# A change to a kernel

A Trainium2 kernel in raw Bass. Each change is traced through the code before it is run; then its result is given, and at the end why.

## The inputs

From the reference program:

~~~python
D_MODEL = 2048
BATCH = 1
SEQ = 256
DEPTH = 1
CHUNK = 64
MIX_WIDTH = D_MODEL
GLA_HEADS = 4
GLA_DV = MIX_WIDTH // 2 // GLA_HEADS
GLA_DK = GLA_DV // 2
GLA_GATE_RANK = 16
GLA_TAU = 16.0
RET_HEADS = 4
RET_DV = MIX_WIDTH // 2 // RET_HEADS
RET_DK = RET_DV
ROPE_BASE = 10000.0
PEER_HEADS = 8
PEER_NKEYS = 128
PEER_N = PEER_NKEYS * PEER_NKEYS
PEER_QDIM = 256
PEER_TOPK = 16
PEER_TOKEN_BLOCK = 128
LN_EPS = 1e-5
DEEPNORM_ALPHA = (2 * DEPTH) ** 0.25
DEEPNORM_BETA = (8 * DEPTH) ** -0.25
PROJ_SIZES = (GLA_HEADS * GLA_DK, GLA_HEADS * GLA_DK, GLA_HEADS * GLA_DV, GLA_HEADS * GLA_DV, GLA_GATE_RANK,
              RET_HEADS * RET_DK, RET_HEADS * RET_DK, RET_HEADS * RET_DV, RET_HEADS * RET_DV)
PROJ_COLS = sum(PROJ_SIZES)
VALUE_SLOTS = (2, 7)
kernel_name = "hybrid_gla_retention_peer_block"
_drawn_inputs = setup_inputs
def setup_inputs(seed: int = 0) -> dict:
    key = jax.random.key(seed)
    ks = jax.random.split(key, 16)
    f32 = jnp.float32
    def nrm(k, shape, scale):
        return jax.random.normal(k, shape, f32) * scale
    col_scale = jnp.concatenate([jnp.full((n,), DEEPNORM_BETA if i in VALUE_SLOTS else 1.0, f32)
                                 for i, n in enumerate(PROJ_SIZES)])
    return {
        "x": nrm(ks[0], (BATCH, SEQ, D_MODEL), 1.0),
        "w_in": nrm(ks[1], (DEPTH, D_MODEL, PROJ_COLS), D_MODEL ** -0.5) * col_scale,
        "w_gla_gate_up": nrm(ks[2], (DEPTH, GLA_GATE_RANK, GLA_HEADS * GLA_DK), GLA_GATE_RANK ** -0.5),
        "b_gla_gate": nrm(ks[3], (DEPTH, GLA_HEADS * GLA_DK), 0.1),
        "gla_norm_g": 1.0 + nrm(ks[4], (DEPTH, GLA_HEADS * GLA_DV), 0.02),
        "ret_norm_g": 1.0 + nrm(ks[5], (DEPTH, RET_HEADS * RET_DV), 0.02),
        "w_out": nrm(ks[6], (DEPTH, MIX_WIDTH, D_MODEL), MIX_WIDTH ** -0.5 * DEEPNORM_BETA),
        "ln1_g": 1.0 + nrm(ks[7], (DEPTH, D_MODEL), 0.02),
        "ln1_b": nrm(ks[8], (DEPTH, D_MODEL), 0.02),
        "w_peer_q": nrm(ks[9], (DEPTH, D_MODEL, PEER_HEADS * PEER_QDIM), D_MODEL ** -0.5),
        "peer_subkeys": nrm(ks[10], (DEPTH, PEER_HEADS, 2, PEER_NKEYS, PEER_QDIM // 2), (PEER_QDIM // 2) ** -0.5),
        "peer_u": nrm(ks[11], (DEPTH, PEER_N, D_MODEL), D_MODEL ** -0.5),
        "peer_v": nrm(ks[12], (DEPTH, PEER_N, D_MODEL), DEEPNORM_BETA),
        "ln2_g": 1.0 + nrm(ks[13], (DEPTH, D_MODEL), 0.02),
        "ln2_b": nrm(ks[14], (DEPTH, D_MODEL), 0.02),
    }
def setup_inputs(seed=0):
    import zlib
    import numpy as np
    out = dict(_drawn_inputs(seed))
    spreads = {}
    factors = {'gla_norm_g': 3.24, 'ret_norm_g': 3.302, 'ln2_g': 2.781, 'ln2_b': 2.788}
    for name, (base, spread) in spreads.items():
        noise = np.random.default_rng([zlib.crc32(name.encode()), seed]).standard_normal(out[name].shape)
        drawn = base * np.exp(spread * noise) if base else spread * noise
        out[name] = jnp.asarray(drawn.astype(out[name].dtype))
    for name, factor in factors.items():
        out[name] = (out[name] * factor).astype(out[name].dtype)
    return out
~~~

## The kernel

This version passes the check below. Parts that the changes do not touch are left out, as marked.

~~~python
import numpy as np
from contextlib import ExitStack
import concourse.bass as bass
from concourse import mybir
F32 = mybir.dt.float32
F32R = mybir.dt.float32r
U32 = mybir.dt.uint32
ALU = mybir.AluOpType
ACT = mybir.ActivationFunctionType
AX = mybir.AxisListType
P = 128
T, D = 256, 2048
TT, KT = T // P, D // P
CH = 64
NCH = T // CH
GH, GDK, GDV = 4, 128, 256
RH, RDK, RDV = 4, 256, 256
RANK = 16
PH, NK, TOPK = 8, 128, 16
COL = 512
EPS = 1e-5
ALPHA = 2 ** 0.25
LOW = -3.0e38
GQ, GV, GLR = 0, 1024, 3072
RQ, RV = GLR + RANK, GLR + RANK + 2048
A_END, B_END, O_END, Q_END = 6, 14, 18, 22
LEVELS = 6
SLOT = (0, 2, 1)
LOG_GAMMA = np.log(1.0 - 2.0 ** (-5.0 - np.arange(RH, dtype=np.float32))).astype(np.float32)
CHUNK_DECAY = np.exp(LOG_GAMMA * CH).astype(np.float32)
KEEP = {"ident": P, "iota": P, "iota16": TOPK}
MIX = {"cos": T, "sin": T, "scan": T, "masks": (LEVELS + 1) * P, "dintra": RH * P, "qdec": RH * T, "kdec": RH}
def constants():
    c = {}
    c["ident"] = np.eye(P, dtype=np.float32)
    c["iota"] = np.broadcast_to(np.arange(P, dtype=np.float32), (P, P))
    c["iota16"] = np.broadcast_to(np.arange(TOPK, dtype=np.float32), (P, TOPK))
    half = RDK // 2
    inv = np.float32(10000.0) ** (-np.arange(half, dtype=np.float32) / np.float32(half))
    ang = np.arange(T, dtype=np.float32)[None, :] * inv.astype(np.float32)[:, None]
    c["cos"], c["sin"] = np.cos(ang), np.sin(ang)
    t = np.arange(T)
    c["scan"] = np.broadcast_to((t % CH != 0).astype(np.float32), (P, T))
    m, n = np.meshgrid(np.arange(P), np.arange(P), indexing="ij")
    masks = [(m // (CH >> l) == n // (CH >> l)) & (m // (CH >> (l + 1)) != n // (CH >> (l + 1))) for l in range(LEVELS)]
    c["masks"] = np.concatenate([*masks, m == n], axis=1)
    same = m // CH == n // CH
    scale = np.float32(RDK ** -0.5)
    c["dintra"] = np.concatenate([np.where(same, np.exp(g * np.abs(m - n).astype(np.float32)), 0) * scale for g in LOG_GAMMA], axis=1)
    i = (t % CH).astype(np.float32)
    c["qdec"] = np.concatenate([np.broadcast_to(np.exp(g * (i + 1)), (P, T)) for g in LOG_GAMMA], axis=1)
    c["kdec"] = np.stack([np.exp(g * (CH - 1 - i[:P])) * scale for g in LOG_GAMMA], axis=1)
    pack = lambda names: np.ascontiguousarray(np.concatenate([c[k].astype(np.float32) for k in names], axis=1))
    return pack(KEEP), pack(MIX)
def build(nc, x, w_in, w_up, b_gate, gla_g, ret_g, w_out, ln1_g, ln1_b, w_q, subkeys, peer_u, peer_v,
          ln2_g, ln2_b, keep_c, mix_c, out):
    ctx = ExitStack()
    with ctx:
        sem = lambda name: ctx.enter_context(nc.semaphore(name))
        base = -(-nc.sbuf_base // 64) * 64
        K = 1024
        def at(name, off, shape, dt=F32):
            return nc.alloc_sbuf_tensor_at(name, shape, dt, offset=base + off)
        BIG, HT, WRK, CST = 0, 128 * K, 160 * K, 200 * K
        act_w = at("act_w", BIG, [P, P, T])
        xT_hi, xT_lo = at("xT_hi", HT, [P, KT, T], F32R), at("xT_lo", HT + 16 * K, [P, KT, T], F32R)
# ... lines 67 to 80 left out
        small = at("small", CST + 5 * K, [P, 256])
        keepc = at("keepc", CST, [P, sum(KEEP.values())])
        HL = BIG + 32 * K
# ... lines 84 to 100 left out
        scores = at("scores", BIG + 80 * K, [P, TT, 2 * PH, NK])
        scores2 = at("scores2", BIG, [P, TT, 2 * PH, NK])
        cand = at("cand", BIG + 16 * K, [P, TT * PH, TOPK * TOPK])
        cand2 = at("cand2", BIG + 32 * K, [P, TT * PH, TOPK * TOPK])
        pick = at("pick", BIG + 48 * K, [P, TT * PH * TOPK, TOPK])
        vals = at("vals", BIG + 112 * K, [P, TT, 2 * PH, TOPK])
        idx_u = at("idx_u", BIG + 114 * K, [P, TT, 2 * PH, TOPK], U32)
        idx_f = at("idx_f", BIG + 116 * K, [P, TT, PH, 2, TOPK])
        tops = at("tops", BIG + 118 * K, [P, TT * PH, TOPK])
        sel_u = at("sel_u", BIG + 119 * K, [P, TT * PH, TOPK], U32)
        sel_ab = at("sel_ab", BIG + 120 * K, [P, 2, TT * PH, TOPK], U32)
        sel_f = at("sel_f", BIG + 122 * K, [P, 2, TT * PH, TOPK])
        ijg = at("ijg", BIG + 124 * K, [P, 3, TT, P])
        ijgT = at("ijgT", CST + 2 * K, [P, 3, T])
        u_raw = at("u_raw", WRK, [P, 2, 4 * COL])
        u_t = at("u_t", WRK + 16 * K, [P, 2, 8 * P])
        u_hi = at("u_hi", WRK + 24 * K, [P, 2, 8 * P], F32R)
        u_lo = at("u_lo", WRK + 32 * K, [P, 2, 8 * P], F32R)
        hot_j = at("hot_j", WRK, [P, 2, 4, P])
        hot_i = at("hot_i", WRK + 4 * K, [P, 2, 4, P])
# ... lines 121 to 128 left out
        h1_dram = nc.dram_tensor("h1_dram", [T, D], F32, kind="Internal").ap()
        def cols(tensor, table, name):
            off = 0
            for k, n in table.items():
                if k == name:
                    return tensor[:, off:off + n]
                off += n
        ident = cols(keepc, KEEP, "ident")
        iota = cols(keepc, KEEP, "iota")
        iota16 = cols(keepc, KEEP, "iota16")
# ... lines 139 to 142 left out
        rstd = small[:, 136:152]
# ... lines 144 to 146 left out
        gmax = small[:, 200:216]
        wup_sb = wup[0:RANK, :]
        glrT = at("glrT", CST + 2 * K, [P, T])
        ps = ctx.enter_context(nc.psum_tensor("ps", [P, 8, 512], F32))
        def bank(i, n=1):
            return ps[:, i:i + n, :].rearrange("p a b -> p (a b)")
# ... lines 153 to 165 left out
        sk_in, sk_mm, sk_sb, score_mm, score_sb = (sem(n) for n in ("sk_in", "sk_mm", "sk_sb", "score_mm", "score_sb"))
        soft_d, soft_e, ijg_done, ijg_mm, ijg_sb = (sem(n) for n in ("soft_d", "soft_e", "ijg_done", "ijg_mm", "ijg_sb"))
        u_in = [sem("u_in0"), sem("u_in1")]
        uhalf_free, uhi_done, ulo_done, uparts_free, uacc_free = (
            sem(n) for n in ("uhalf_free", "uhi_done", "ulo_done", "uparts_free", "uacc_free"))
        hot_done, spread_mm, spread_free = sem("hot_done"), sem("spread_mm"), sem("spread_free")
# ... lines 172 to 178 left out
        u_rows = peer_u[0].rearrange("(i b l) (q d) -> i q l b d", b=4, l=32, q=4)
        v_rows = peer_v[0].rearrange("(i j) d -> i j d", j=P)
        def raw_count(g):
            return 16 * (g + 1) if not isinstance(g, int) or g < O_END else 16 * O_END + 64 * (g + 1 - O_END)
        block = ctx.enter_context(nc.Block())
        @block.sync
        def _(sp):
# ... lines 186 to 193 left out
            def load(g, w, col):
                for kq in range(4):
                    sp.wait_ge(raw_free, 4 * g + kq + 1)
                    sp.dma_start(raw[:, kq, :].rearrange("p (k n) -> p k n", k=4),
                                 w_rows(w, kq)[:, :, bass.ds(col, COL)]).then_inc(raw_in[kq], 16)
# ... lines 199 to 227 left out
            sp.sem_inc(uhalf_free, 4)
            sp.wait_ge(h1_out, 16)
            sp.wait_ge(tr_lo, 24)
            with sp.Fori(0, P // 2) as ii:
                for s in range(2):
                    sp.wait_ge(uhalf_free, ii * 4 + 2 * s + 2)
                    for q in range(4):
                        sp.dma_start(u_raw[32 * q:32 * q + 32, s, :].rearrange("p (b d) -> p b d", b=4),
                                     u_rows[bass.ds(ii * 2 + s, 1), q].rearrange("i l b d -> l (i b) d")).then_inc(u_in[s], 16)
            sp.sem_inc(vraw_free, 4)
            sp.wait_ge(uparts_free, 2 + 2 * P)
# ... lines 239 to 250 left out
        def act_transposed(act, use):
            for c in range(KT // 2):
                q = use * 8 + c
                act.wait_ge(tr_done, q + 1)
                act.activation(xT_hi[:, 2 * c:2 * c + 2, :].rearrange("p a b -> p (a b)"), bank(4 + c % 4), ACT.Copy).then_inc(tr_hi, 1)
        def silu_sb_of(s):
            return silu_sb[:, :, s * K:(s + 1) * K]
        @block.scalar
        def _(act):
# ... lines 260 to 264 left out
            def hi_step(g, kq):
                act.wait_ge(raw_in[kq], raw_count(g))
                act.wait_ge(parts_free, 4 * g + kq + 1)
                act.activation(w_hi[:, kq % 2, :], raw[:, kq, :], ACT.Copy).then_inc(hi_done, 1)
            def evac_n(g, par, dst, tile):
                act.wait_ge(parts_free, 2 + 4 * (g + 1))
                act.activation(dst[:, bass.ds(tile, 4), :], bank(2 * par, 2).rearrange("p (a b) -> p a b", a=4), ACT.Copy).then_inc(acc_free, 1)
            def evac_t(g, par, col):
                act.wait_ge(parts_free, 2 + 4 * (g + 1))
                act.activation(proj_t[:, :, bass.ds(col, COL)], ps[:, 2 * par:2 * par + 2, :], ACT.Copy).then_inc(acc_free, 1)
            def group_n(g, par, dst, g0, evac=True):
                for kq in range(4):
                    hi_step(g, kq)
                    if kq == 0 and evac:
                        evac_n(g - 1, 1 - par, dst, 4 * (g - 1 - g0))
            def group_t(g, par, evac=True):
                for kq in range(4):
                    hi_step(g, kq)
                    if kq == 0 and evac:
                        evac_t(g - 1, 1 - par, (g - 1 - A_END) * COL)
# ... lines 285 to 340 left out
            for a in range(TT):
                act.wait_ge(score_mm, a + 1)
                act.activation(scores[:, a].rearrange("p a b -> p (a b)"), bank(4 * a, 4), ACT.Copy).then_inc(score_sb, 1)
            act.wait_ge(soft_d, 1)
            act.activation(tops[:], tops[:], ACT.Exp).then_inc(soft_e, 1)
            act.wait_ge(ijg_mm, 1)
            act.activation(ijgT[:].rearrange("p a b -> p (a b)"), bank(0, 2)[:, 0:3 * T], ACT.Copy).then_inc(ijg_sb, 1)
            def gelu(i, par):
                act.wait_ge(uparts_free, 2 * i + 4)
                act.activation(act_w[:, bass.ds(i, 1), :].rearrange("p a t -> p (a t)"), bank(par)[:, 0:T], ACT.Gelu).then_inc(uacc_free, 1)
            def u_tile(i, par, evac=True):
                for f in range(2):
                    act.wait_ge(uhalf_free, 4 + 2 * i + f + 1)
                    act.wait_ge(uparts_free, 2 * i + f + 1)
                    act.activation(u_hi[:, f, :], u_t[:, f, :], ACT.Copy).then_inc(uhi_done, 1)
                    if f == 0 and evac:
                        gelu(i - 1, 1 - par)
            u_tile(0, 0, evac=False)
            u_tile(1, 1)
            with act.Fori(1, P // 2) as ii:
                for s in range(2):
                    u_tile(ii * 2 + s, s)
            gelu(P - 1, 1)
            act.wait_ge(spread_free, 2 + T // 4)
# ... lines 365 to 397 left out
        def _(dve):
# ... lines 399 to 402 left out
            def lo_step(g, kq):
                dve.wait_ge(hi_done, 4 * g + kq + 1)
                dve.tensor_tensor(w_lo[:, kq % 2, :], raw[:, kq, :], w_hi[:, kq % 2, :].bitcast(F32), ALU.subtract).then_inc(raw_free, 1)
# ... lines 406 to 559 left out
            for a in range(TT):
                dve.wait_ge(score_sb, a + 1)
                for r in range(2 * PH):
                    dve.max(vals[:, a, r, 0:8], scores[:, a, r, :])
            dve.drain()
            for a in range(TT):
                for r in range(2 * PH):
                    dve.max_index(idx_u[:, a, r, 0:8], vals[:, a, r, 0:8], scores[:, a, r, :])
                    dve.match_replace(scores2[:, a, r, :], vals[:, a, r, 0:8], scores[:, a, r, :], LOW)
            dve.drain()
            for a in range(TT):
                for r in range(2 * PH):
                    dve.max(vals[:, a, r, 8:16], scores2[:, a, r, :])
            dve.drain()
            for a in range(TT):
                for r in range(2 * PH):
                    dve.max_index(idx_u[:, a, r, 8:16], vals[:, a, r, 8:16], scores2[:, a, r, :])
            for a in range(TT):
                v = vals[:, a].rearrange("p (h s) k -> p h s k", s=2)
                for h in range(PH):
                    dve.tensor_tensor(cand[:, a * PH + h, :].rearrange("p (a b) -> p a b", a=TOPK),
                                      v[:, h, 0, :].unsqueeze(2).to_broadcast([P, TOPK, TOPK]),
                                      v[:, h, 1, :].unsqueeze(1).to_broadcast([P, TOPK, TOPK]), ALU.add)
            dve.drain()
            dve.tensor_copy(idx_f[:].rearrange("p a h s k -> p (a h s k)"), idx_u[:].rearrange("p a r k -> p (a r k)"))
            for n in range(TT * PH):
                dve.max(tops[:, n, 0:8], cand[:, n, :])
            dve.drain()
            for n in range(TT * PH):
                dve.max_index(sel_u[:, n, 0:8], tops[:, n, 0:8], cand[:, n, :])
                dve.match_replace(cand2[:, n, :], tops[:, n, 0:8], cand[:, n, :], LOW)
            dve.drain()
            for n in range(TT * PH):
                dve.max(tops[:, n, 8:16], cand2[:, n, :])
            dve.drain()
            for n in range(TT * PH):
                dve.max_index(sel_u[:, n, 8:16], tops[:, n, 8:16], cand2[:, n, :])
            dve.tensor_copy(gmax[:], tops[:, :, 0])
            dve.drain()
            dve.tensor_tensor(tops[:], tops[:], gmax[:].unsqueeze(2).to_broadcast([P, TT * PH, TOPK]), ALU.subtract).then_inc(soft_d, 1)
            dve.tensor_scalar(sel_ab[:, 0], sel_u[:], 4, None, ALU.logical_shift_right)
            dve.tensor_scalar(sel_ab[:, 1], sel_u[:], 15, None, ALU.bitwise_and)
            dve.drain()
            dve.tensor_copy(sel_f[:], sel_ab[:])
            dve.drain()
            for s in range(2):
                if s:
                    dve.drain()
                dve.tensor_tensor(pick[:], sel_f[:, s].rearrange("p n k -> p (n k)").unsqueeze(2).to_broadcast([P, TT * P, TOPK]),
                                  iota16.unsqueeze(1).to_broadcast([P, TT * P, TOPK]), ALU.is_equal)
                dve.drain()
                for n in range(TT * PH):
                    p4 = pick[:, n * TOPK:(n + 1) * TOPK, :]
                    dve.tensor_tensor(p4, p4, idx_f[:, n // PH, n % PH, s, :].unsqueeze(1).to_broadcast([P, TOPK, TOPK]), ALU.mult)
                dve.drain()
                dve.tensor_reduce(ijg[:, s].rearrange("p a k -> p (a k)"), pick[:], AX.X, ALU.add)
            dve.wait_ge(soft_e, 1)
            dve.tensor_reduce(gmax[:], tops[:], AX.X, ALU.add)
            dve.drain()
            dve.reciprocal(rstd[:], gmax[:])
            dve.drain()
            dve.tensor_tensor(ijg[:, 2].rearrange("p a (h k) -> p (a h) k", k=TOPK), tops[:],
                              rstd[:].unsqueeze(2).to_broadcast([P, TT * PH, TOPK]), ALU.mult).then_inc(ijg_done, 1)
            def u_transpose(ii, s, f):
                if f == 0:
                    dve.wait_ge(u_in[s], ii * 64 + 64)
                if not (isinstance(ii, int) and 2 * s + f < 2):
                    dve.wait_ge(ulo_done, ii * 4 + 2 * s + f - 1)
                src = u_raw[:, s, :].rearrange("p (b f l) -> p b f l", b=4, l=32)[:, :, 8 * f:8 * f + 8, :]
                dst = u_t[:, f, :].rearrange("p (f b l) -> p b f l", f=8, b=4)
                for b in range(4):
                    ins = dve.transpose(dst[:, b], src[:, b])
                ins.then_inc(uhalf_free, 1)
            def u_low(half, f):
                dve.wait_ge(uhi_done, half + 1)
                ins = dve.tensor_tensor(u_lo[:, f, :], u_t[:, f, :], u_hi[:, f, :].bitcast(F32), ALU.subtract)
                ins.then_inc(ulo_done, 1)
            def u_tile(ii, s, first=False):
                for f in range(2):
                    u_transpose(ii, s, f)
                    if not (first and f == 0):
                        u_low(ii * 4 + 2 * s + f - 1, 1 - f)
            u_tile(0, 0, first=True)
            u_tile(0, 1)
            with dve.Fori(1, P // 2) as ii:
                for s in range(2):
                    u_tile(ii, s)
            u_low(2 * P - 1, 1)
            dve.wait_ge(ijg_sb, 1)
            dve.wait_ge(uacc_free, 2 + P)
            grid = act_w[:].rearrange("p i t -> p t i")
            def hot(tg, r):
                dve.wait_ge(spread_mm, 2 * tg + r + 1)
                for k in range(4):
                    t = bass.ds(tg * 8 + (4 * r + k), 1)
                    dve.tensor_scalar(hot_j[:, r, k, :], iota, ijgT[:, 1, t], None, ALU.is_equal)
                    ins = dve.tensor_scalar(hot_i[:, r, k, :], iota, ijgT[:, 0, t], ijgT[:, 2, t], ALU.is_equal, ALU.mult)
                ins.then_inc(hot_done, 1)
            def spread(tg, r, q):
                dve.wait_ge(spread_mm, 2 + q + 1)
                g4 = grid[:, bass.ds(tg, 4), :]
                dve.tensor_tensor(g4, g4, bank(2 + r).rearrange("p (t i) -> p t i", t=4), ALU.mult).then_inc(spread_free, 1)
            dve.sem_inc(spread_mm, 2)
            hot(0, 0)
            hot(0, 1)
            spread(0, 0, 0)
            with dve.Fori(1, T // 8) as tg:
                hot(tg, 0)
                spread(tg * 8 - 4, 1, 2 * tg - 1)
                hot(tg, 1)
                spread(tg * 8, 0, 2 * tg)
            spread(T - 4, 1, T // 4 - 1)
# ... lines 672 to 684 left out
        def _(pool):
            pool.wait_ge(stat_done, 1)
            pool.tensor_tensor(rstd[:], var16[:], power[:], ALU.pow).then_inc(rstd_done, 1)
            for use in range(2):
                pool.wait_ge(ln_stat, use + 1)
                pool.tensor_tensor(rstd[:, 0:TT], var16[:, 0:TT], power[:, 0:TT], ALU.pow).then_inc(ln_rstd, 1)
        @block.tensor
        def _(pe):
            def transposed(src, use, tiles):
                for c in range(KT // 2):
                    q = use * 8 + c
                    if c >= 4:
                        pe.wait_ge(tr_lo, q - 3)
                    for k in range(2):
                        for a in range(TT):
                            o = (k * TT + a) * P
                            ins = pe.transpose(bank(4 + c % 4)[:, o:o + P], tiles(src, a, 2 * c + k), ident)
                    ins.then_inc(tr_done, 1)
            by_tile = lambda s, a, k: s[:, a, k * P:(k + 1) * P]
            def three(o, lh, ll, rh, rl, start, stop, lint=False):
                pe.matmul(o, lh, rh, start=start, stop=False, skip_group_check=lint)
                pe.matmul(o, lh, rl, start=False, stop=False, skip_group_check=lint)
                return pe.matmul(o, ll, rh, start=False, stop=stop, skip_group_check=lint)
# ... lines 708 to 778 left out
            def values(h, a, ret):
                return proj_t[:, a, 2 * K * ret + h * GDV:2 * K * ret + (h + 1) * GDV]
            def half(c):
                return slice(CH * (c % 2), CH * (c % 2) + CH)
# ... lines 783 to 851 left out
            pe.wait_ge(ijg_done, 1)
            pe.wait_ge(score_sb, 2)
            for s in range(3):
                for a in range(TT):
                    o = (s * TT + a) * P
                    ins = pe.transpose(bank(0, 2)[:, o:o + P], ijg[:, s, a, :], ident)
            ins.then_inc(ijg_mm, 1)
            pe.wait_ge(ijg_sb, 1)
            pe.sem_inc(uparts_free, 2)
            pe.sem_inc(uacc_free, 2)
            with pe.Fori(0, P // 2) as ii:
                for s in range(2):
                    pe.wait_ge(uacc_free, ii * 2 + s + 1)
                    for f in range(2):
                        pe.wait_ge(ulo_done, ii * 4 + 2 * s + f + 1)
                        for k in range(8):
                            c = slice(k * P, (k + 1) * P)
                            kt = 8 * f + k
                            ins = three(bank(s)[:, 0:T], u_hi[:, f, c], u_lo[:, f, c], xT_hi[:, kt, :], xT_lo[:, kt, :], kt == 0, kt == KT - 1)
                        ins.then_inc(uparts_free, 1)
            pe.sem_inc(spread_free, 2)
            with pe.Fori(0, T // 8) as tg:
                for r in range(2):
                    pe.wait_ge(hot_done, tg * 2 + r + 1)
                    pe.wait_ge(spread_free, tg * 2 + r + 1)
                    for k in range(4):
                        ins = pe.matmul(bank(2 + r)[:, k * P:(k + 1) * P], hot_j[:, r, k, :], hot_i[:, r, k, :], start=True, stop=True)
                    ins.then_inc(spread_mm, 1)
            pe.sem_inc(vparts_free, 2)
            pe.wait_ge(spread_free, 2 + T // 4)
            def v_tile(i, s, start=False, stop=False):
                pe.wait_ge(vraw_free, 4 + i + 1)
                for a in range(TT):
                    t = slice(a * P, (a + 1) * P)
                    mh, ml = m_hi[:, s % 2, t], m_lo[:, s % 2, t]
                    for p, (m, v) in enumerate(((mh, v_hi), (mh, v_lo), (ml, v_hi))):
                        for c in range(4):
                            ins = pe.matmul(bank(4 * a + c), m, v[:, s % 2, c * 512:(c + 1) * 512], start=start and p == 0, stop=stop and p == 2)
                ins.then_inc(vparts_free, 1)
# ... lines 891 to 897 left out
_INS = ["x", "w_in", "w_gla_gate_up", "b_gla_gate", "gla_norm_g", "ret_norm_g", "w_out", "ln1_g", "ln1_b",
        "w_peer_q", "peer_subkeys", "peer_u", "peer_v", "ln2_g", "ln2_b"]
def kernel(**inputs):
# ... lines 901 to 905 left out
    for name, a in [(n, inputs[n]) for n in _INS] + [("keep_c", keep_c), ("mix_c", mix_c)]:
        a = np.ascontiguousarray(a)
        arrays[f"in_{name}"] = a
        args.append(nc.dram_tensor(f"in_{name}", a.shape, mybir.dt.from_np(a.dtype), kind="ExternalInput").ap())
    args.append(nc.dram_tensor("out_0", (1, T, D), F32, kind="ExternalOutput").ap())
# ... lines 911 to 914 left out
~~~

## The check

Each version is built for the chip and then run in the instruction-level simulator with its race detector on. The run must end, and the outputs must be finite and agree with the reference within bounds. A version can fail by a data race, a semaphore race, a deadlock, NaN or inf, wrong values, a read of memory that it has not written, or a refusal by the build. The simulator fills memory that was never written with NaN and refuses most reads of bytes that still belong to an earlier tile.

## Change 1, to the kernel above

~~~diff
--- before.py
+++ after.py
@@ -23,18 +23,20 @@
 LOW = -3.0e38
 GQ, GV, GLR = 0, 1024, 3072
 RQ, RV = GLR + RANK, GLR + RANK + 2048
+U_ROUTE, U_ONES = 48, 64
 A_END, B_END, O_END, Q_END = 6, 14, 18, 22
 LEVELS = 6
 SLOT = (0, 2, 1)
 LOG_GAMMA = np.log(1.0 - 2.0 ** (-5.0 - np.arange(RH, dtype=np.float32))).astype(np.float32)
 CHUNK_DECAY = np.exp(LOG_GAMMA * CH).astype(np.float32)
-KEEP = {"ident": P, "iota": P, "iota16": TOPK}
+KEEP = {"ident": P, "iota": P, "iota16": TOPK, "one": 1}
 MIX = {"cos": T, "sin": T, "scan": T, "masks": (LEVELS + 1) * P, "dintra": RH * P, "qdec": RH * T, "kdec": RH}
 def constants():
     c = {}
     c["ident"] = np.eye(P, dtype=np.float32)
     c["iota"] = np.broadcast_to(np.arange(P, dtype=np.float32), (P, P))
     c["iota16"] = np.broadcast_to(np.arange(TOPK, dtype=np.float32), (P, TOPK))
+    c["one"] = np.ones((P, 1))
     half = RDK // 2
     inv = np.float32(10000.0) ** (-np.arange(half, dtype=np.float32) / np.float32(half))
     ang = np.arange(T, dtype=np.float32)[None, :] * inv.astype(np.float32)[:, None]
@@ -78,7 +80,7 @@
         glr_hi = at("glr_hi", BIG + 64 * K, [P, KT, P], F32R)
         glr_lo = at("glr_lo", BIG + 72 * K, [P, KT, P], F32R)
         wup = at("wup", WRK + 37 * K, [P, GH * GDK])
-        small = at("small", CST + 5 * K, [P, 256])
+        small = at("small", CST + 17 * K // 4, [P, 256])
         keepc = at("keepc", CST, [P, sum(KEEP.values())])
         HL = BIG + 32 * K
         b_cum, lvl_e, lvl_q, lvl_k, q_in, k_out, k_outT, a_gla = (
@@ -99,10 +101,10 @@
         sk_raw = at("sk_raw", BIG + 96 * K, [P, 2 * PH, P])
         skT = at("skT", BIG + 104 * K, [P, 2 * PH, P])
         scores = at("scores", BIG + 80 * K, [P, TT, 2 * PH, NK])
-        scores2 = at("scores2", BIG, [P, TT, 2 * PH, NK])
-        cand = at("cand", BIG + 16 * K, [P, TT * PH, TOPK * TOPK])
-        cand2 = at("cand2", BIG + 32 * K, [P, TT * PH, TOPK * TOPK])
-        pick = at("pick", BIG + 48 * K, [P, TT * PH * TOPK, TOPK])
+        scores2 = at("scores2", BIG + 64 * K, [P, TT, 2 * PH, NK])
+        cand = at("cand", BIG + 96 * K, [P, TT * PH, TOPK * TOPK])
+        cand2 = at("cand2", BIG + 80 * K, [P, TT * PH, TOPK * TOPK])
+        pick = at("pick", BIG + 64 * K, [P, TT * PH * TOPK, TOPK])
         vals = at("vals", BIG + 112 * K, [P, TT, 2 * PH, TOPK])
         idx_u = at("idx_u", BIG + 114 * K, [P, TT, 2 * PH, TOPK], U32)
         idx_f = at("idx_f", BIG + 116 * K, [P, TT, PH, 2, TOPK])
@@ -111,13 +113,14 @@
         sel_ab = at("sel_ab", BIG + 120 * K, [P, 2, TT * PH, TOPK], U32)
         sel_f = at("sel_f", BIG + 122 * K, [P, 2, TT * PH, TOPK])
         ijg = at("ijg", BIG + 124 * K, [P, 3, TT, P])
-        ijgT = at("ijgT", CST + 2 * K, [P, 3, T])
+        ijgT = at("ijgT", CST + 5 * K // 4, [P, 3, T])
         u_raw = at("u_raw", WRK, [P, 2, 4 * COL])
-        u_t = at("u_t", WRK + 16 * K, [P, 2, 8 * P])
-        u_hi = at("u_hi", WRK + 24 * K, [P, 2, 8 * P], F32R)
-        u_lo = at("u_lo", WRK + 32 * K, [P, 2, 8 * P], F32R)
-        hot_j = at("hot_j", WRK, [P, 2, 4, P])
-        hot_i = at("hot_i", WRK + 4 * K, [P, 2, 4, P])
+        u_t = at("u_t", WRK + 16 * K, [P, 4, 4 * P])
+        u_lo = at("u_lo", WRK + 16 * K, [P, 4, 4 * P], F32R)
+        u_hi = at("u_hi", WRK + 24 * K, [P, 4, 4 * P], F32R)
+        gelu_sb = at("gelu_sb", CST + 21 * K // 4, [P, 2, T])
+        hot_j = at("hot_j", WRK + 32 * K, [P, 2, 4, P])
+        hot_i = at("hot_i", WRK + 36 * K, [P, 2, 4, P])
         v_raw = at("v_raw", HT, [P, 4, D])
         v_hi = at("v_hi", HT + 32 * K, [P, 2, D], F32R)
         v_lo = at("v_lo", HT + 48 * K, [P, 2, D], F32R)
@@ -135,6 +138,7 @@
                 off += n
         ident = cols(keepc, KEEP, "ident")
         iota = cols(keepc, KEEP, "iota")
+        one = cols(keepc, KEEP, "one")
         iota16 = cols(keepc, KEEP, "iota16")
         mc = lambda name: cols(mixc, MIX, name)
         bias4 = small[:, 0:4]
@@ -146,7 +150,7 @@
         last_e = small[:, 184:200]
         gmax = small[:, 200:216]
         wup_sb = wup[0:RANK, :]
-        glrT = at("glrT", CST + 2 * K, [P, T])
+        glrT = at("glrT", CST + 5 * K // 4, [P, T])
         ps = ctx.enter_context(nc.psum_tensor("ps", [P, 8, 512], F32))
         def bank(i, n=1):
             return ps[:, i:i + n, :].rearrange("p a b -> p (a b)")
@@ -166,8 +170,8 @@
         sk_in, sk_mm, sk_sb, score_mm, score_sb = (sem(n) for n in ("sk_in", "sk_mm", "sk_sb", "score_mm", "score_sb"))
         soft_d, soft_e, ijg_done, ijg_mm, ijg_sb = (sem(n) for n in ("soft_d", "soft_e", "ijg_done", "ijg_mm", "ijg_sb"))
         u_in = [sem("u_in0"), sem("u_in1")]
-        uhalf_free, uhi_done, ulo_done, uparts_free, uacc_free = (
-            sem(n) for n in ("uhalf_free", "uhi_done", "ulo_done", "uparts_free", "uacc_free"))
+        ut_done, uhi_done, ulo_done, uparts_free, gelu_done, gelu_free = (
+            sem(n) for n in ("ut_done", "uhi_done", "ulo_done", "uparts_free", "gelu_done", "gelu_free"))
         hot_done, spread_mm, spread_free = sem("hot_done"), sem("spread_mm"), sem("spread_free")
         v_in = [sem(f"v_in{i}") for i in range(4)]
         v_hi_done, vraw_free, vparts_free = sem("v_hi_done"), sem("vraw_free"), sem("vparts_free")
@@ -225,17 +229,20 @@
                     sp.wait_ge(h1_done, 2)
                     sp.dma_start(sk_raw[:], subkeys[0].rearrange("h s k d -> k (h s) d")).then_inc(sk_in, 16)
                     sp.dma_start(h1_dram.rearrange("(a p) d -> p a d", p=P), y_sb[:]).then_inc(h1_out, 16)
-            sp.sem_inc(uhalf_free, 4)
             sp.wait_ge(h1_out, 16)
             sp.wait_ge(tr_lo, 24)
-            with sp.Fori(0, P // 2) as ii:
+            def load_u(ii, s):
+                for q in range(4):
+                    sp.dma_start(u_raw[32 * q:32 * q + 32, s, :].rearrange("p (b d) -> p b d", b=4),
+                                 u_rows[bass.ds(ii * 2 + s, 1), q].rearrange("i l b d -> l (i b) d")).then_inc(u_in[s], 16)
+            load_u(0, 0)
+            load_u(0, 1)
+            with sp.Fori(1, P // 2) as ii:
                 for s in range(2):
-                    sp.wait_ge(uhalf_free, ii * 4 + 2 * s + 2)
-                    for q in range(4):
-                        sp.dma_start(u_raw[32 * q:32 * q + 32, s, :].rearrange("p (b d) -> p b d", b=4),
-                                     u_rows[bass.ds(ii * 2 + s, 1), q].rearrange("i l b d -> l (i b) d")).then_inc(u_in[s], 16)
+                    sp.wait_ge(ut_done, ii * 8 + 4 * s - 4)
+                    load_u(ii, s)
             sp.sem_inc(vraw_free, 4)
-            sp.wait_ge(uparts_free, 2 + 2 * P)
+            sp.wait_ge(uparts_free, 4 + 4 * P)
             with sp.Fori(0, P // 4) as ii:
                 for s in range(4):
                     sp.wait_ge(vraw_free, ii * 4 + s + 1)
@@ -341,27 +348,42 @@
             for a in range(TT):
                 act.wait_ge(score_mm, a + 1)
                 act.activation(scores[:, a].rearrange("p a b -> p (a b)"), bank(4 * a, 4), ACT.Copy).then_inc(score_sb, 1)
+            def gelu(i, par, far):
+                act.wait_ge(uparts_free, 4 * i + 8)
+                if far:
+                    act.wait_ge(gelu_free, i - U_ONES + 1)
+                    act.activation(gelu_sb[:, par, :], bank(par)[:, 0:T], ACT.Gelu).then_inc(gelu_done, 1)
+                else:
+                    act.activation(act_w[:, bass.ds(i, 1), :].rearrange("p a t -> p (a t)"), bank(par)[:, 0:T], ACT.Gelu).then_inc(gelu_done, 1)
+            def u_tile(i, par, evac=True, far=False):
+                for f in range(4):
+                    act.wait_ge(ut_done, 4 * i + f + 1)
+                    act.activation(u_hi[:, f, :], u_t[:, f, :], ACT.Copy).then_inc(uhi_done, 1)
+                if evac:
+                    gelu(i - 1, 1 - par, far)
+            u_tile(0, 0, evac=False)
+            u_tile(1, 1)
+            with act.Fori(1, (U_ROUTE - 12) // 2) as ii:
+                for s in range(2):
+                    u_tile(ii * 2 + s, s)
             act.wait_ge(soft_d, 1)
             act.activation(tops[:], tops[:], ACT.Exp).then_inc(soft_e, 1)
-            act.wait_ge(ijg_mm, 1)
-            act.activation(ijgT[:].rearrange("p a b -> p (a b)"), bank(0, 2)[:, 0:3 * T], ACT.Copy).then_inc(ijg_sb, 1)
-            def gelu(i, par):
-                act.wait_ge(uparts_free, 2 * i + 4)
-                act.activation(act_w[:, bass.ds(i, 1), :].rearrange("p a t -> p (a t)"), bank(par)[:, 0:T], ACT.Gelu).then_inc(uacc_free, 1)
-            def u_tile(i, par, evac=True):
-                for f in range(2):
-                    act.wait_ge(uhalf_free, 4 + 2 * i + f + 1)
-                    act.wait_ge(uparts_free, 2 * i + f + 1)
-                    act.activation(u_hi[:, f, :], u_t[:, f, :], ACT.Copy).then_inc(uhi_done, 1)
-                    if f == 0 and evac:
-                        gelu(i - 1, 1 - par)
-            u_tile(0, 0, evac=False)
-            u_tile(1, 1)
-            with act.Fori(1, P // 2) as ii:
+            with act.Fori((U_ROUTE - 12) // 2, U_ROUTE // 2) as ii:
                 for s in range(2):
                     u_tile(ii * 2 + s, s)
-            gelu(P - 1, 1)
-            act.wait_ge(spread_free, 2 + T // 4)
+            act.wait_ge(ijg_mm, 1)
+            act.activation(ijgT[:].rearrange("p a b -> p (a b)"), bank(4, 2)[:, 0:3 * T], ACT.Copy).then_inc(ijg_sb, 1)
+            with act.Fori(U_ROUTE // 2, U_ONES // 2) as ii:
+                for s in range(2):
+                    u_tile(ii * 2 + s, s)
+            act.sem_inc(gelu_free, 2)
+            u_tile(U_ONES, 0)
+            u_tile(U_ONES + 1, 1, far=True)
+            with act.Fori(U_ONES // 2 + 1, P // 2) as ii:
+                for s in range(2):
+                    u_tile(ii * 2 + s, s, far=True)
+            gelu(P - 1, 1, True)
+            act.wait_ge(gelu_free, 2 + P - U_ONES)
             with act.Fori(0, P // 4) as ii:
                 for s in range(4):
                     i = ii * 4 + s
@@ -557,118 +579,139 @@
             with dve.Fori(O_END, Q_END) as g:
                 for kq in range(4):
                     lo_step(g, kq)
-            for a in range(TT):
-                dve.wait_ge(score_sb, a + 1)
-                for r in range(2 * PH):
-                    dve.max(vals[:, a, r, 0:8], scores[:, a, r, :])
-            dve.drain()
-            for a in range(TT):
-                for r in range(2 * PH):
-                    dve.max_index(idx_u[:, a, r, 0:8], vals[:, a, r, 0:8], scores[:, a, r, :])
-                    dve.match_replace(scores2[:, a, r, :], vals[:, a, r, 0:8], scores[:, a, r, :], LOW)
-            dve.drain()
-            for a in range(TT):
-                for r in range(2 * PH):
-                    dve.max(vals[:, a, r, 8:16], scores2[:, a, r, :])
-            dve.drain()
-            for a in range(TT):
-                for r in range(2 * PH):
-                    dve.max_index(idx_u[:, a, r, 8:16], vals[:, a, r, 8:16], scores2[:, a, r, :])
-            for a in range(TT):
-                v = vals[:, a].rearrange("p (h s) k -> p h s k", s=2)
-                for h in range(PH):
-                    dve.tensor_tensor(cand[:, a * PH + h, :].rearrange("p (a b) -> p a b", a=TOPK),
-                                      v[:, h, 0, :].unsqueeze(2).to_broadcast([P, TOPK, TOPK]),
-                                      v[:, h, 1, :].unsqueeze(1).to_broadcast([P, TOPK, TOPK]), ALU.add)
-            dve.drain()
-            dve.tensor_copy(idx_f[:].rearrange("p a h s k -> p (a h s k)"), idx_u[:].rearrange("p a r k -> p (a r k)"))
-            for n in range(TT * PH):
-                dve.max(tops[:, n, 0:8], cand[:, n, :])
-            dve.drain()
-            for n in range(TT * PH):
-                dve.max_index(sel_u[:, n, 0:8], tops[:, n, 0:8], cand[:, n, :])
-                dve.match_replace(cand2[:, n, :], tops[:, n, 0:8], cand[:, n, :], LOW)
-            dve.drain()
-            for n in range(TT * PH):
-                dve.max(tops[:, n, 8:16], cand2[:, n, :])
-            dve.drain()
-            for n in range(TT * PH):
-                dve.max_index(sel_u[:, n, 8:16], tops[:, n, 8:16], cand2[:, n, :])
-            dve.tensor_copy(gmax[:], tops[:, :, 0])
-            dve.drain()
-            dve.tensor_tensor(tops[:], tops[:], gmax[:].unsqueeze(2).to_broadcast([P, TT * PH, TOPK]), ALU.subtract).then_inc(soft_d, 1)
-            dve.tensor_scalar(sel_ab[:, 0], sel_u[:], 4, None, ALU.logical_shift_right)
-            dve.tensor_scalar(sel_ab[:, 1], sel_u[:], 15, None, ALU.bitwise_and)
-            dve.drain()
-            dve.tensor_copy(sel_f[:], sel_ab[:])
-            dve.drain()
-            for s in range(2):
-                if s:
-                    dve.drain()
-                dve.tensor_tensor(pick[:], sel_f[:, s].rearrange("p n k -> p (n k)").unsqueeze(2).to_broadcast([P, TT * P, TOPK]),
-                                  iota16.unsqueeze(1).to_broadcast([P, TT * P, TOPK]), ALU.is_equal)
-                dve.drain()
-                for n in range(TT * PH):
-                    p4 = pick[:, n * TOPK:(n + 1) * TOPK, :]
-                    dve.tensor_tensor(p4, p4, idx_f[:, n // PH, n % PH, s, :].unsqueeze(1).to_broadcast([P, TOPK, TOPK]), ALU.mult)
-                dve.drain()
-                dve.tensor_reduce(ijg[:, s].rearrange("p a k -> p (a k)"), pick[:], AX.X, ALU.add)
-            dve.wait_ge(soft_e, 1)
-            dve.tensor_reduce(gmax[:], tops[:], AX.X, ALU.add)
-            dve.drain()
-            dve.reciprocal(rstd[:], gmax[:])
-            dve.drain()
-            dve.tensor_tensor(ijg[:, 2].rearrange("p a (h k) -> p (a h) k", k=TOPK), tops[:],
-                              rstd[:].unsqueeze(2).to_broadcast([P, TT * PH, TOPK]), ALU.mult).then_inc(ijg_done, 1)
-            def u_transpose(ii, s, f):
+            def u_quarter(ii, s, f):
                 if f == 0:
                     dve.wait_ge(u_in[s], ii * 64 + 64)
-                if not (isinstance(ii, int) and 2 * s + f < 2):
-                    dve.wait_ge(ulo_done, ii * 4 + 2 * s + f - 1)
-                src = u_raw[:, s, :].rearrange("p (b f l) -> p b f l", b=4, l=32)[:, :, 8 * f:8 * f + 8, :]
-                dst = u_t[:, f, :].rearrange("p (f b l) -> p b f l", f=8, b=4)
-                for b in range(4):
-                    ins = dve.transpose(dst[:, b], src[:, b])
-                ins.then_inc(uhalf_free, 1)
-            def u_low(half, f):
-                dve.wait_ge(uhi_done, half + 1)
-                ins = dve.tensor_tensor(u_lo[:, f, :], u_t[:, f, :], u_hi[:, f, :].bitcast(F32), ALU.subtract)
-                ins.then_inc(ulo_done, 1)
-            def u_tile(ii, s, first=False):
-                for f in range(2):
-                    u_transpose(ii, s, f)
-                    if not (first and f == 0):
-                        u_low(ii * 4 + 2 * s + f - 1, 1 - f)
-            u_tile(0, 0, first=True)
-            u_tile(0, 1)
-            with dve.Fori(1, P // 2) as ii:
+                dve.wait_ge(uparts_free, ii * 8 + 4 * s + f + 1)
+                dve.transpose(u_t[:, f, :].rearrange("p (f b l) -> p b f l", f=4, b=4),
+                              u_raw[:, s, :].rearrange("p (b f l) -> p b f l", b=4, l=32)[:, :, 4 * f:4 * f + 4, :]).then_inc(ut_done, 1)
+            def route_best(stage, part):
+                a, rows = part // 2, range(8 * (part % 2), 8 * (part % 2) + 8)
+                sums = range(4 * part, 4 * part + 4)
+                dve.drain()
+                if stage == 0:
+                    if part % 2 == 0:
+                        dve.wait_ge(score_sb, a + 1)
+                    for r in rows:
+                        dve.max(vals[:, a, r, 0:8], scores[:, a, r, :])
+                elif stage == 1:
+                    for r in rows:
+                        dve.max_index(idx_u[:, a, r, 0:8], vals[:, a, r, 0:8], scores[:, a, r, :])
+                        dve.match_replace(scores2[:, a, r, :], vals[:, a, r, 0:8], scores[:, a, r, :], LOW)
+                elif stage == 2:
+                    for r in rows:
+                        dve.max(vals[:, a, r, 8:16], scores2[:, a, r, :])
+                elif stage == 3:
+                    v = vals[:, a].rearrange("p (h s) k -> p h s k", s=2)
+                    for r in rows:
+                        dve.max_index(idx_u[:, a, r, 8:16], vals[:, a, r, 8:16], scores2[:, a, r, :])
+                    for n in sums:
+                        h = n % PH
+                        dve.tensor_tensor(cand[:, n, :].rearrange("p (a b) -> p a b", a=TOPK),
+                                          v[:, h, 0, :].unsqueeze(2).to_broadcast([P, TOPK, TOPK]),
+                                          v[:, h, 1, :].unsqueeze(1).to_broadcast([P, TOPK, TOPK]), ALU.add)
+                elif stage == 4:
+                    for n in sums:
+                        dve.max(tops[:, n, 0:8], cand[:, n, :])
+                elif stage == 5:
+                    for n in sums:
+                        dve.max_index(sel_u[:, n, 0:8], tops[:, n, 0:8], cand[:, n, :])
+                        dve.match_replace(cand2[:, n, :], tops[:, n, 0:8], cand[:, n, :], LOW)
+                elif stage == 6:
+                    for n in sums:
+                        dve.max(tops[:, n, 8:16], cand2[:, n, :])
+                else:
+                    for n in sums:
+                        dve.max_index(sel_u[:, n, 8:16], tops[:, n, 8:16], cand2[:, n, :])
+            def route_split():
+                dve.drain()
+                dve.tensor_copy(gmax[:], tops[:, :, 0])
+                dve.tensor_copy(idx_f[:].rearrange("p a h s k -> p (a h s k)"), idx_u[:].rearrange("p a r k -> p (a r k)"))
+                dve.tensor_scalar(sel_ab[:, 0], sel_u[:], 4, None, ALU.logical_shift_right)
+                dve.tensor_scalar(sel_ab[:, 1], sel_u[:], 15, None, ALU.bitwise_and)
+                dve.drain()
+                dve.tensor_tensor(tops[:], tops[:], gmax[:].unsqueeze(2).to_broadcast([P, TT * PH, TOPK]), ALU.subtract).then_inc(soft_d, 1)
+                dve.tensor_copy(sel_f[:], sel_ab[:])
+            def route_pick(s, a, stage):
+                rows = slice(a * P, (a + 1) * P)
+                dve.drain()
+                if stage == 0:
+                    dve.tensor_tensor(pick[:, rows], sel_f[:, s, a * PH:(a + 1) * PH].rearrange("p n k -> p (n k)").unsqueeze(2).to_broadcast([P, P, TOPK]),
+                                      iota16.unsqueeze(1).to_broadcast([P, P, TOPK]), ALU.is_equal)
+                elif stage == 1:
+                    p4 = pick[:, rows].rearrange("p (h k) a -> p h k a", h=PH)
+                    dve.tensor_tensor(p4, p4, idx_f[:, a, :, s, :].unsqueeze(2).to_broadcast([P, PH, TOPK, TOPK]), ALU.mult)
+                else:
+                    dve.tensor_reduce(ijg[:, s, a], pick[:, rows], AX.X, ALU.add)
+            def route_gates():
+                dve.wait_ge(soft_e, 1)
+                dve.drain()
+                dve.tensor_reduce(gmax[:], tops[:], AX.X, ALU.add)
+                dve.drain()
+                dve.reciprocal(rstd[:], gmax[:])
+                dve.drain()
+                dve.tensor_tensor(ijg[:, 2].rearrange("p a (h k) -> p (a h) k", k=TOPK), tops[:],
+                                  rstd[:].unsqueeze(2).to_broadcast([P, TT * PH, TOPK]), ALU.mult).then_inc(ijg_done, 1)
+            for i in range(U_ROUTE):
+                for f in range(4):
+                    u_quarter(i // 2, i % 2, f)
+                if i < 32:
+                    route_best(i // 4, i % 4)
+                elif i == 32:
+                    route_split()
+                elif i < 45:
+                    route_pick((i - 33) // 6, (i - 33) // 3 % 2, (i - 33) % 3)
+                elif i == 45:
+                    route_gates()
+            dve.wait_ge(ijg_sb, 1)
+            with dve.Fori(U_ROUTE // 2, U_ONES // 2) as ii:
                 for s in range(2):
-                    u_tile(ii, s)
-            u_low(2 * P - 1, 1)
-            dve.wait_ge(ijg_sb, 1)
-            dve.wait_ge(uacc_free, 2 + P)
+                    for f in range(4):
+                        u_quarter(ii, s, f)
+                    dve.tensor_copy(act_w[:, bass.ds(U_ONES + (ii * 2 + s - U_ROUTE) * 4, 4), :], one.unsqueeze(2).to_broadcast([P, 4, T]))
             grid = act_w[:].rearrange("p i t -> p t i")
-            def hot(tg, r):
-                dve.wait_ge(spread_mm, 2 * tg + r + 1)
-                for k in range(4):
-                    t = bass.ds(tg * 8 + (4 * r + k), 1)
+            def hot(q, r, ks):
+                for k in ks:
+                    if k == 0:
+                        dve.wait_ge(spread_mm, q + 1)
+                    t = bass.ds(q * 4 + k, 1)
                     dve.tensor_scalar(hot_j[:, r, k, :], iota, ijgT[:, 1, t], None, ALU.is_equal)
                     ins = dve.tensor_scalar(hot_i[:, r, k, :], iota, ijgT[:, 0, t], ijgT[:, 2, t], ALU.is_equal, ALU.mult)
-                ins.then_inc(hot_done, 1)
-            def spread(tg, r, q):
+                if ks[-1] == 3:
+                    ins.then_inc(hot_done, 1)
+            def spread(q, r):
+                dve.drain()
                 dve.wait_ge(spread_mm, 2 + q + 1)
-                g4 = grid[:, bass.ds(tg, 4), :]
+                g4 = grid[:, bass.ds(q * 4, 4), :]
                 dve.tensor_tensor(g4, g4, bank(2 + r).rearrange("p (t i) -> p t i", t=4), ALU.mult).then_inc(spread_free, 1)
+            def weigh(i, s):
+                dve.drain()
+                dve.wait_ge(gelu_done, i + 1)
+                row = act_w[:, bass.ds(i, 1), :].rearrange("p a t -> p (a t)")
+                dve.tensor_tensor(row, row, gelu_sb[:, s, :], ALU.mult).then_inc(gelu_free, 1)
+            def u_spread_tile(ii, s, first=False):
+                q = ii * 2 + s - U_ONES
+                u_quarter(ii, s, 0)
+                hot(q, s, (0, 1))
+                u_quarter(ii, s, 1)
+                hot(q, s, (2, 3))
+                u_quarter(ii, s, 2)
+                if first and s == 1:
+                    dve.wait_ge(gelu_done, U_ONES)
+                if not (first and s == 0):
+                    spread(q - 1, 1 - s)
+                u_quarter(ii, s, 3)
+                if not first:
+                    weigh(ii * 2 + s - 2, s)
             dve.sem_inc(spread_mm, 2)
-            hot(0, 0)
-            hot(0, 1)
-            spread(0, 0, 0)
-            with dve.Fori(1, T // 8) as tg:
-                hot(tg, 0)
-                spread(tg * 8 - 4, 1, 2 * tg - 1)
-                hot(tg, 1)
-                spread(tg * 8, 0, 2 * tg)
-            spread(T - 4, 1, T // 4 - 1)
+            for s in range(2):
+                u_spread_tile(U_ONES // 2, s, first=True)
+            with dve.Fori(U_ONES // 2 + 1, P // 2) as ii:
+                for s in range(2):
+                    u_spread_tile(ii, s)
+            spread(P - U_ONES - 1, 1)
+            weigh(P - 2, 0)
+            weigh(P - 1, 1)
             with dve.Fori(0, P // 4) as ii:
                 for s in range(4):
                     i = ii * 4 + s
@@ -685,9 +728,15 @@
         def _(pool):
             pool.wait_ge(stat_done, 1)
             pool.tensor_tensor(rstd[:], var16[:], power[:], ALU.pow).then_inc(rstd_done, 1)
-            for use in range(2):
+            def ln_power(use):
                 pool.wait_ge(ln_stat, use + 1)
                 pool.tensor_tensor(rstd[:, 0:TT], var16[:, 0:TT], power[:, 0:TT], ALU.pow).then_inc(ln_rstd, 1)
+            ln_power(0)
+            with pool.Fori(0, P) as i:
+                for f in range(4):
+                    pool.wait_ge(uhi_done, i * 4 + f + 1)
+                    pool.tensor_tensor(u_lo[:, f, :], u_t[:, f, :], u_hi[:, f, :].bitcast(F32), ALU.subtract).then_inc(ulo_done, 1)
+            ln_power(1)
         @block.tensor
         def _(pe):
             def transposed(src, use, tiles):
@@ -849,36 +898,46 @@
                 for r in range(2 * PH):
                     ins = pe.matmul(bank(4 * a, 4)[:, r * NK:(r + 1) * NK], qT[:, r, a * P:(a + 1) * P], skT[:, r, :], start=True, stop=True)
                 ins.then_inc(score_mm, 1)
+            pe.wait_ge(score_sb, 2)
+            pe.sem_inc(uparts_free, 4)
+            def u_tile(ii, s, first=False, spreads=False):
+                i = ii * 2 + s
+                if not first:
+                    pe.wait_ge(gelu_done, i - 1)
+                for f in range(4):
+                    pe.wait_ge(ulo_done, ii * 8 + 4 * s + f + 1)
+                    for k in range(4):
+                        c = slice(k * P, (k + 1) * P)
+                        kt = 4 * f + k
+                        ins = three(bank(s)[:, 0:T], u_hi[:, f, c], u_lo[:, f, c], xT_hi[:, kt, :], xT_lo[:, kt, :], kt == 0, kt == KT - 1)
+                    ins.then_inc(uparts_free, 1)
+                if spreads:
+                    q = i - U_ONES
+                    pe.wait_ge(hot_done, q + 1)
+                    pe.wait_ge(spread_free, q + 1)
+                    for k in range(4):
+                        ins = pe.matmul(bank(2 + s)[:, k * P:(k + 1) * P], hot_j[:, s, k, :], hot_i[:, s, k, :], start=True, stop=True)
+                    ins.then_inc(spread_mm, 1)
+            for s in range(2):
+                u_tile(0, s, first=True)
+            with pe.Fori(1, U_ROUTE // 2) as ii:
+                for s in range(2):
+                    u_tile(ii, s)
             pe.wait_ge(ijg_done, 1)
-            pe.wait_ge(score_sb, 2)
             for s in range(3):
                 for a in range(TT):
                     o = (s * TT + a) * P
-                    ins = pe.transpose(bank(0, 2)[:, o:o + P], ijg[:, s, a, :], ident)
+                    ins = pe.transpose(bank(4, 2)[:, o:o + P], ijg[:, s, a, :], ident)
             ins.then_inc(ijg_mm, 1)
-            pe.wait_ge(ijg_sb, 1)
-            pe.sem_inc(uparts_free, 2)
-            pe.sem_inc(uacc_free, 2)
-            with pe.Fori(0, P // 2) as ii:
+            with pe.Fori(U_ROUTE // 2, U_ONES // 2) as ii:
                 for s in range(2):
-                    pe.wait_ge(uacc_free, ii * 2 + s + 1)
-                    for f in range(2):
-                        pe.wait_ge(ulo_done, ii * 4 + 2 * s + f + 1)
-                        for k in range(8):
-                            c = slice(k * P, (k + 1) * P)
-                            kt = 8 * f + k
-                            ins = three(bank(s)[:, 0:T], u_hi[:, f, c], u_lo[:, f, c], xT_hi[:, kt, :], xT_lo[:, kt, :], kt == 0, kt == KT - 1)
-                        ins.then_inc(uparts_free, 1)
+                    u_tile(ii, s)
             pe.sem_inc(spread_free, 2)
-            with pe.Fori(0, T // 8) as tg:
-                for r in range(2):
-                    pe.wait_ge(hot_done, tg * 2 + r + 1)
-                    pe.wait_ge(spread_free, tg * 2 + r + 1)
-                    for k in range(4):
-                        ins = pe.matmul(bank(2 + r)[:, k * P:(k + 1) * P], hot_j[:, r, k, :], hot_i[:, r, k, :], start=True, stop=True)
-                    ins.then_inc(spread_mm, 1)
+            with pe.Fori(U_ONES // 2, P // 2) as ii:
+                for s in range(2):
+                    u_tile(ii, s, spreads=True)
             pe.sem_inc(vparts_free, 2)
-            pe.wait_ge(spread_free, 2 + T // 4)
+            pe.wait_ge(gelu_free, 2 + P - U_ONES)
             def v_tile(i, s, start=False, stop=False):
                 pe.wait_ge(vraw_free, 4 + i + 1)
                 for a in range(TT):
~~~

### Trace

1. Hunks in order.
- Constants: `U_ROUTE, U_ONES = 48, 64`, and a `one` column in `KEEP`.
- Layout: `small`, `ijgT`, `glrT`, `scores2`, `cand`, `cand2`, `pick`, `hot_j`, `hot_i` move. `u_t`, `u_lo`, `u_hi` become four quarters, with `u_lo` on `u_t`'s bytes. `gelu_sb` is new.
- Semaphores: `uhalf_free` and `uacc_free` give way to `ut_done`, `gelu_done`, `gelu_free`.
- SP: `load_u` waits on `ut_done`; the v loads wait for 4+4P.
- ACT: the u tiles start before Exp and the `ijgT` copy (now banks 4-5); far gelus go to `gelu_sb`.
- DVE: routing is cut into slices between `u_quarter` calls; then ones rows, spread and `weigh`.
- Pool: takes the low-part subtract.
- PE: quarters, `ijg` transposes in banks 4-5, spread matmuls inside u tiles.

2. CST space. `keepc` is 273 floats, 1092 bytes. `ijgT` runs 1280..4352, `small` 4352..5376, `gelu_sb` 5376..7424. `glrT` takes 1280..2304. No printed overlap. The end is 204800+7424 = 212224 bytes above `base`; the Trainium skill's SBUF page gives about 208 KiB usable (212992), which leaves 768 bytes for the starting base. The total fits if `base` is small or is itself the scratch carveout. Some buffer declarations are left out, so a neighbour at CST+6K cannot be excluded.

3. Big region. `act_w` row i is at i·1024 bytes, so rows 0..63 end at 64K. `scores2` 64-80K, `scores` 80-96K, `cand` 96-112K, with `cand2` on `scores` and `pick` on `scores2`, and the rest from 112K up. Gelus 0..63 therefore never touch routing data. `cand2` sits on `scores`: it is written in stage 5 (i=20..23), and `scores` is last read in stage 1 (i=4..7), same engine with drains. `pick` on `scores2`: written from i=33, last read i=15. `cand` covers `skT`: stage 3 follows `score_sb` 2, and score matmuls are finished by then. These close.

4. First trips. PE does `pe.wait_ge(score_sb, 2)` and `pe.sem_inc(uparts_free, 4)`. DVE tile 0 quarter f waits f+1, which is at most 4, and `u_in[0]` 64. SP loads only after `h1_out` and `tr_lo` 24, as the loads did before. ACT copies on `ut_done` 4i+f+1, Pool subtracts on `uhi_done`, PE multiplies on `ulo_done`. Tile 1 quarter 0 waits for 5, meaning PE finished (0,0); so `u_t`, `u_hi` and `u_lo` slot f are free. ACT needs no own wait on `uparts_free`, since `ut_done` follows DVE's wait. `u_raw[0]` for tile 2 waits for `ut_done` 8-4 = 4, all of tile 0.

5. Can the in-place `u_lo` lose `u_t` early? `pool.wait_ge(uhi_done, i * 4 + f + 1)` comes after ACT's read, the operands are equal patterns in SBUF, and each Q7 core stays on its own partitions. DVE refills only after PE reports. No hazard. Pool runs `ln_power(0)` before and `ln_power(1)` after, in the needed order.

6. Transpose shape. `u_t` is 4·4·32 = 512, the source slice [P,4,4,32]; the former per-b loop is merged into one instruction with three free dims. Stream chunks of 32 stay paired as before, and kt=4f+k matches. The Trainium skill does not give the transpose instruction's dimension limit; its SBUF page describes a 4-D tensor layout, which has room. `route_pick` stage 1 multiplies [P,8,16,16]: three free dims, agreeing with the three 3-D patterns stated for `s3s3d3_tt`. The risk is small, not zero.

7. PSUM. Tile i uses bank i%2 and waits `gelu_done` ≥ i-1, hence gelu(i-2) has read it. Gelu(i) waits 4i+8 = 4+4(i+1), the whole tile. Tiles 0 and 1 follow `score_sb` 2, which also frees banks 4-5 for `ijg`. Spread uses 2+s, guarded by `spread_free` q+1, i.e. spread(q-2). No bank meets two engines.

8. Routing slices. Stage i//4, part i%4: part 0 covers rows 0..7 and sums 0..3, heads 0..3, rows 2h+s; part 3 covers a=1, sums 12..15. Each call opens with `dve.drain()`, and dependent stages are four calls apart. `route_split` drains before subtracting `gmax` and copying `sel_ab`. Picks i=33..44 give s, a, stage each once.

9. Deadlock around routing? ACT waits `soft_d` after tile 35; DVE issues it at i=32. DVE waits `soft_e` at i=45, after quarters of tile 45, which need PE tile 44 and so ACT past Exp; Exp needs only i=32. PE waits `ijg_done` after tile 47, produced at i=45. ACT then copies `ijgT` after tile 47, and DVE waits `ijg_sb` before tile 48, having issued every quarter to 47. No cycle.

10. Ones. For i=48..63, rows 64+(i-48)·4 cover 64..127. They overwrite `tops` and `ijg`, but `ijg_sb` 1 implies PE's transposes finished. `one` is column 272 of `keepc`, broadcast [P,4,T]; its source is the packed input constant.

11. Spread phase. Tile 64: hot 0 waits `spread_mm` 1 of the initial 2; PE tile 64 then raises it to 3. Tile 65 waits `gelu_done` 64, issued in ACT `u_tile(64)` after quarters DVE already delivered; then spread(0) waits 3. Tile 66: spread(1) waits 4 from PE tile 65, then weigh(64,0) waits `gelu_done` 65 from ACT tile 65, raising `gelu_free` to 3, exactly what gelu(66) waits for. Middle trips repeat. Tile 127: spread(62), weigh(125) make `gelu_free` 64, enough for gelu(127). Spread(63) waits 66; weigh(127) makes `gelu_free` 66, the value ACT and PE await.

12. Values: rows 64..127 hold 1·spread, with each row multiplied once by its gelu; every t is covered by q=0..63. Later spreads touch other tokens, and drains order the shared row. `gelu_sb` slot i%2 agrees between gelu and weigh.

13. Mixed increments. `spread_mm` gets DVE's 2 before PE's first add, through `hot_done`; `gelu_free` gets ACT's 2 before DVE's first add, through `gelu_done` 65; `spread_free` likewise through `spread_mm`. No ambiguous wait.

14. Tail. v loads over `xT` wait 4+4·128 = 516, PE's final count. `v_hi` and `v_lo` cover `u_raw`, `u_t`, `u_hi`, and ACT waits `gelu_free` 66 first. Anything hidden on `hot_j`'s new bytes is behind spread(63), which waited for PE's last hot read.

15. Forecast: no fault followed to failure. The riskiest access is `spread` over all rows while ACT still produces gelus; `dve.wait_ge(gelu_done, U_ONES)` and the separate `gelu_sb` close it. Residual doubt is the tight space and the merged transpose. A pass is expected.

Verdict before the run: it passes the check (chance of passing: 85 in 100).

### Result

The version passed the check.

## Why change 1 passed

A near version failed with a data race:

~~~text
RaceCondition: Single-core race (core 0)
READ(act_w_49) without proper synchronization with prior op WRITE(act_w_49) which is Activation instruction #497, but this READ is only synchronized with Activation instructions through #496.
Prior Instruction I-1218 : ACT Activation wait:S[uparts_free]>=260 out=[dt.float32@act_w_49_set+16128:[[32768, 128], [1, 256]]] in=[dt.float32@ps_set+512:[[4096, 128], [1, 256]], 0, 1, 0] func=ActivationFunctionType.Gelu  update:S[gelu_done]++1
[cut]
~~~

From that version to this one:

~~~diff
--- before.py
+++ after.py
@@ -697,4 +697,6 @@
                 hot(q, s, (2, 3))
                 u_quarter(ii, s, 2)
+                if first and s == 1:
+                    dve.wait_ge(gelu_done, U_ONES)
                 if not (first and s == 0):
                     spread(q - 1, 1 - s)
~~~

The weakest place is the first `spread`. It reads and writes `grid`, all rows of `act_w` for four tokens, when, without a wait, ACT's `gelu(63)` could still be writing row 63. `dve.wait_ge(gelu_done, U_ONES)` keeps it right: 64 increments mean gelus 0 to 63 have finished. Later gelus write `gelu_sb`, and `weigh` waits for each.

The near version lacks that wait. Its message names a Gelu with `S[uparts_free]>=260`; 4i+8 = 260 gives i = 63, and offset 16128 is 63·256, row 63. The reader is cut off; it is likely `spread(0, 0)`, reached through `spread(q - 1, 1 - s)`.

`spread`'s own wait, `spread_mm` 3, follows PE's tile 64. That proves only `gelu_done` 63 (PE's wait `i - 1`), and that ACT's four copies of tile 64 are done. The Gelu is issued after those copies, which fits "only synchronized with Activation instructions through #496" against #497.

The deciding rule is in the message, an unsynchronized read after a write. The Trainium skill's overview supports it: engines run in parallel and are ordered only by semaphores.

The trace in hindsight. The forecast was right. Steps 11 and 15 decided it: step 11 found that tile 65 waits for `gelu_done` 64 before `spread(0)`, and step 15 named that same line as the one closing the riskiest access, which is the line the near version lacks. One statement was false as written: step 2's "No printed overlap" passes over `glrT` (1280..2304), which lies on the bytes of `ijgT` (1280..4352), as the two also shared CST+2K before the change; it did not affect the forecast. No other false step was found. Step 2's possible neighbour at CST+6K rested on left-out declarations, and step 6 on an unstated dimension limit for the merged transpose. The passing run settles both for this build and simulator: the layout fits without a reported fault and the transpose gives accepted values. A run on the chip: not run.

To carry over. When an engine's elementwise step spans all rows of a buffer whose rows another engine fills one by one, check that some wait before its first trip covers the last row's write, since a wait on a third engine may prove only earlier rows.
